# A change to a kernel

A Trainium2 kernel in raw Bass. Each change is traced through the code before it is run; then its result is given, and at the end why.

## The inputs

From the reference program:

~~~python
D_MODEL = 1024
BATCH = 1
SEQ = 256
DEPTH = 2
N_MEM = 256
HEAD_DIM = 64
N_MEM_HEADS = 4
MEM_WIDTH = N_MEM_HEADS * HEAD_DIM
CONV_WIDTH = D_MODEL - MEM_WIDTH
CONV_K = 3
N_Q_HEADS = CONV_WIDTH // HEAD_DIM
N_KV_HEADS = 4
GROUP = N_Q_HEADS // N_KV_HEADS
Q_WIDTH = N_Q_HEADS * HEAD_DIM
KV_WIDTH = N_KV_HEADS * HEAD_DIM
A_PROJ = 3 * CONV_WIDTH + MEM_WIDTH
B_PROJ = Q_WIDTH + MEM_WIDTH
WINDOW = 128
BLOCK = 128
REL_BUCKETS = 32
REL_MAX_DIST = 128
D_FF = ((8 * D_MODEL + 3 * 256 - 1) // (3 * 256)) * 256
N_A = DEPTH // 2
N_B = DEPTH - N_A
EPS = 1e-5
N_MIXERS = 2
N_ML_LAYERS = (DEPTH + 1) // 2
N_NSA_LAYERS = DEPTH // 2
RMS_EPS = 1e-6
LN_EPS = 1e-6
NEG_INF = -1e30
ML_INNER = 2 * D_MODEL
ML_HEADS = 4
ML_DH = ML_INNER // ML_HEADS
ML_CONV = 4
ML_QKV_BLK = 4
ML_NBLK = ML_INNER // ML_QKV_BLK
ML_CHUNK = 64
NSA_HEADS = 16
NSA_GROUPS = 4
NSA_HPG = NSA_HEADS // NSA_GROUPS
NSA_DK = 64
NSA_DV = 64
NSA_INNER = NSA_HEADS * NSA_DV
ROPE_DIM = NSA_DK // 4
def setup_inputs(seed=0):
    out = dict(first_inputs(seed))
    for name, value in second_inputs(seed + 1).items():
        if name != "x":
            out[name + "_2"] = value
    return out
def setup_inputs(seed=0):
    import zlib
    import numpy as np
    out = dict(_drawn_inputs(seed))
    spreads = {}
    factors = {'kv_norm': 3.934,
     'b_sinks': 6.75,
     'mem_norm': 7.967,
     'ml_conv_b_2': 3.077,
     'ml_ln_w_2': 5.395,
     'ml_skip_2': 8.0,
     'nsa_norm_2': 8.0,
     'nsa_b_gate_2': 8.0,
     'nsa_cmp_pe_2': 4.659,
     'final_norm_2': 2.957}
    for name, (base, spread) in spreads.items():
        noise = np.random.default_rng([zlib.crc32(name.encode()), seed]).standard_normal(out[name].shape)
        drawn = base * np.exp(spread * noise) if base else spread * noise
        out[name] = __import__('jax').numpy.asarray(drawn.astype(out[name].dtype))
    for name, factor in factors.items():
        out[name] = (out[name] * factor).astype(out[name].dtype)
    return out
~~~

## The kernel

This version passes the check below. Parts that the changes do not touch are left out, as marked.

~~~python
from contextlib import ExitStack
import numpy as np
import concourse.bass as bass
from concourse import mybir
F32 = mybir.dt.float32
F32R = mybir.dt.float32r
ALU = mybir.AluOpType
ACT = mybir.ActivationFunctionType
AX_X = mybir.AxisListType.X
P = 128
T = 256
D = 1024
KC = D // P
# ... lines 14 to 21 left out
ML_HEADS = 4
ML_CH = 16
ML_SCALE = 512 ** -0.5
NCMP = 15
# ... lines 26 to 39 left out
        self.u, self.n, self.bank, self.free = u, n, bank, free
_units = 0
_chunks = []
def _plan(entries, banks):
    global _units
    out = {}
    for i, e in enumerate(entries):
# ... lines 47 to 50 left out
        bank = banks[len(out) % len(banks)] if isinstance(banks, list) else banks(e)
# ... lines 52 to 71 left out
FG = FC // 2
# ... lines 73 to 85 left out
Z_EARLY = (ML_CH - 2, ML_CH - 1)
Z_LATE = ML_CH - 2
def _ml_bank(e):
# ... lines 89 to 96 stand in the diff
PN = _plan(N_PRE, lambda e: N_BANKS[N_PRE.index(e)])
# ... lines 98 to 105 stand in the diff
Y_FFN0 = 8
Y_B = Y_FFN0 + FG
Y_FFN1 = Y_B + 8
Y_ML = Y_FFN1 + FG
Y_N = Y_ML + ML_CH
# ... lines 111 to 114 left out
BY_HALF = ((0, 0), (1, 0), (0, 1), (1, 1))
# ... lines 116 to 129 left out
def build(nc, xT, x_d, memT, mem_d, stream, cols_d, ident_d, causal_d, bias_d, swamask_d, rope_d, sel_d, bd_d, mlw_d,
          gsel_d, gatew_d, w1_d, w2_d, rows_d, out):
    with ExitStack() as ctx:
        def sem(name):
            return ctx.enter_context(nc.semaphore(name))
# ... lines 135 to 137 left out
        def region(nbytes):
            at = top[0]
            top[0] += (nbytes + 31) // 32 * 32
            assert top[0] <= room, (top[0], room)
            return at
        def place(name, at, shape, dt=F32):
            return nc.alloc_sbuf_tensor_at(name, shape, dt, offset=base + at)
        def own(name, shape, dt=F32):
            n = int(np.prod(shape[1:])) * 4
            return place(name, region(n), shape, dt)
# ... lines 148 to 152 left out
        hxa = place("hxa", hxa_at, [P, KC, 2, T], F32R)
# ... lines 154 to 160 left out
        Rm = place("Rm", rm_at, [P, T])
        partner = place("partner", rm_at, [P, T])
        std_at = region(T * 4)
        cols = own("cols", [P, NCOLS])
        ident = own("ident", [P, P])
# ... lines 166 to 172 stand in the diff
        gain2 = own("gain2", [P, KC])
        mcol = own("mcol", [P, 8])
        mssq, mstd, mrt = mcol[:, 0:2], mcol[:, 2:4], mcol[:, 4:6]
        ssq = own("ssq", [P, 8, 2])
        std2 = own("std2", [P, 8, 2])
# ... lines 178 to 180 left out
        diag = own("diag", [P, 2, P])
        nmax = own("nmax", [P, 2, 6])
        sums = own("sums", [P, 3, 6])
        coef = own("coef", [P, 3, 6])
        esink = own("esink", [P, 2, 4])
# ... lines 186 to 198 stand in the diff
        hxb = place("hxb", C, [P, KC, 2, T], F32R)
# ... lines 200 to 205 stand in the diff
        mv = place("mv", E + 4096, [P, 2, 2, T])
        kb = place("kb", E + 8192, [P, 2, T])
        vb = place("vb", E + 10240, [P, 2, T])
        cu = place("cu", E + 8192, [P, T + 2])
        t_u = place("t_u", E + 9248, [P, T])
# ... lines 211 to 233 left out
        mbd = place("mbd", A + 8192, [P, ML_CH, P])
        bdv = place("bdv", F, [P, ML_CH, P])
        xpad = place("xpad", F + 8192, [P, 4, T + 3])
        gsel = place("gsel", F + 12352, [P, 36])
        cacc = place("cacc", C + 16384, [P, T])
# ... lines 239 to 245 stand in the diff
        g_e = place("g_e", A + 3072, [4, T])
# ... lines 247 to 265 stand in the diff
        h1t = place("h1t", E + 10240, [P, P])
        zs = place("zs", F + 8192, [P, 8, T])
        nq = place("nq", Dr, [P, 8, T])
        nqr = place("nqr", Dr + 8192, [P, 8, T])
        kk = place("kk", E, [P, 4, T])
# ... lines 271 to 289 left out
        ps = ctx.enter_context(nc.psum_tensor("ps", [P, 8, 512], F32))
        def col(name, i=0, n=1, rows=slice(0, P)):
            if name == "final1*ml":
                return gain2[:, i:i + 1]
            a = COLS[name][0] + i
            return cols[rows, a:a + n]
# ... lines 296 to 301 left out
        wh_ready, wl_ready, unit_done, proj_taken = (
# ... lines 303 to 308 left out
        x_turned, ssq_ready, std2_ready, rt2_ready, diag_ready, rrow_made, rrow_ready, x1_ready, out_ready, half_ready, xo_made, last_ready = (
            sem(n) for n in ("x_turned", "ssq_ready", "std2_ready", "rt2_ready", "diag_ready", "rrow_made",
                             "rrow_ready", "x1_ready", "out_ready", "half_ready", "xo_made", "last_ready"))
        xg_ready, ms_ready = sem("xg_ready"), sem("ms_ready")
        hi_ready, lo_ready = sem("hi_ready"), sem("lo_ready")
        swamask_landed = sem("swamask_landed")
        silu_ready, prod_ready, yhi_ready, y_ready, acc_done = (
            sem(n) for n in ("silu_ready", "prod_ready", "yhi_ready", "y_ready", "acc_done"))
        gu_copied, gu_taken, gate_ready, gate_scaled, h_ready = (
            sem(n) for n in ("gu_copied", "gu_taken", "gate_ready", "gate_scaled", "h_ready"))
        scores_ready, rowmax_ready, exp_ready, probs_ready, nsinks_ready = (
            sem(n) for n in ("scores_ready", "rowmax_ready", "exp_ready", "probs_ready", "nsinks_ready"))
        turned, pT_copied, pair_out = (sem(n) for n in ("turned", "pT_copied", "pair_out"))
        conv_ready, xconv_ready, qk_ready, qk_copied, v_done, vmean_ready, skip_ready, mbd_ready, gw8_ready, gw8_zeroed = (
            sem(n) for n in ("conv_ready", "xconv_ready", "qk_ready", "qk_copied", "v_done", "vmean_ready",
# ... lines 324 to 338 stand in the diff
            sem(n) for n in ("n_scored", "n_max", "n_cmax", "n_exp", "n_cexp", "n_coef", "n_sel", "n_win", "n_cmp",
                             "n_turned", "n_copied", "n_out", "n_zeroed"))
        glog_done, glog_copied, glog_turned, glog_ready, gexp_ready = (
            sem(n) for n in ("glog_done", "glog_copied", "glog_turned", "glog_ready", "gexp_ready"))
        blk_ready, h1_sum, h1_silu, h1_turned, h1_ready, cmp_sum, cmp_ready = (
# ... lines 344 to 351 stand in the diff
            return zlo[:, c, :] if c < 8 else zhi[:, c - 8, :]
# ... lines 353 to 360 left out
        class Chain:
            def __init__(self, eng, s):
                self.eng, self.sem, self.n = eng, s, 0
# ... lines 364 to 420 left out
        def _(pe):
            def weights(u):
                pe.wait_ge(wl_ready, u + 1)
# ... lines 424 to 432 left out
            def project_part(s, bank, hx, k0, k1, first=None):
                for k in range(k0, k1):
                    if first is not None:
                        pe.wait_ge(lo_ready, first + k + 1)
                    mm = three(ps[:, bank, 0:T], s % RING, slice(k * P, k * P + P), hx,
                               (slice(None), k, 0), (slice(None), k, 1), start=(k == 0), stop=(k == KC - 1))
                return mm
# ... lines 440 to 462 left out
            def accumulate(u, s, yk, first, last, order=BY_HALF, done=True):
                weights(u)
                for t, half in order:
                    tok = slice(t * P, t * P + P)
                    o = ps[:, 2 * t + half, :]
                    wc = slice(512 * half, 512 * half + 512)
                    pe.matmul(o, y[:, yk, 0, tok], wh[:, s % RING, wc], start=first, stop=False,
                              skip_group_check=True)
                    pe.matmul(o, y[:, yk, 1, tok], wh[:, s % RING, wc], start=False, stop=False,
                              skip_group_check=True)
                    mm = pe.matmul(o, y[:, yk, 0, tok], wl[:, s % RING, wc], start=False, stop=last,
                                   skip_group_check=True)
                    if last and (t, half) != (1, 1):
                        mm.then_inc(acc_done, 1)
                if done:
                    mm.then_inc(unit_done, 1)
# ... lines 479 to 604 left out
            def ffn(plan, f, rnd, y0, hs, row):
# ... lines 606 to 611 left out
                def group(g, i=None):
                    def at(n, per):
# ... lines 614 to 703 left out
            for c in range(ML_CH + 3):
# ... lines 705 to 715 left out
                if c == 3:
                    pe.wait_ge(proj_taken, PM["z", Z_EARLY[1]].n + 1)
                if c >= 3:
                    chunk(c - 3)
            def ml_scores(h):
                pe.wait_ge(qk_copied, 4 * h + 4)
                if h >= 2:
                    pe.wait_ge(ml_weighed, h - 1)
# ... lines 724 to 728 left out
                                   start=(c == 0), stop=(c == 3))
# ... lines 730 to 741 stand in the diff
            pe.wait_ge(gsel_landed, 16)
            pe.matmul(ps[0:36, 3, 0:T], gsel[:], gq[:], start=True, stop=True).then_inc(gsum_ready, 1)
# ... lines 744 to 781 stand in the diff
                        pe.wait_ge(ml_weighed, 3)
                    project(PM["z", c], hxa)
            def ml_out(a, b):
                for c in range(a, b):
                    pe.wait_ge(y_ready, Y_ML + c + 1)
                    u = PM_OUT["out", c]
                    accumulate(u, u, c % 4, c == 0, c == ML_CH - 1)
            ml_rows(0)
# ... lines 790 to 820 stand in the diff
                for t in range(16):
                    for kv in range(2):
                        at = (16 * kv + t) * 4 * NCMP
                        mm = pe.matmul(ps[HD * kv:HD * kv + HD, 1, 0:P], blocks64[:, at:at + HD], w1[:, kv, t, :],
# ... lines 825 to 919 left out
            def n_values(p):
# ... lines 921 to 926 left out
                for step in range(6):
                    for h in range(2):
# ... lines 929 to 932 left out
                        v, moving, at = ((vs[:, 0, gc], pt[:, 0:T], 0), (vs[:, 1, gc], pt[:, T:384], P),
# ... lines 934 to 1001 left out
        def _(act):
# ... lines 1003 to 1008 left out
            def ahead(u):
                if u + AHEAD < UNITS:
                    split(u + AHEAD)
# ... lines 1012 to 1030 left out
            def root_table():
                act.activation(warm, eps[:, 0:1], ACT.Sqrt)
# ... lines 1033 to 1244 left out
            for c in range(ML_CH + 3):
                if c < ML_CH:
                    if c == 0:
# ... lines 1248 to 1251 left out
                        for t in range(2):
                            e = act.activation(std2[:, Q_ML, t:t + 1], ssq[:, Q_ML, t:t + 1], ACT.Sqrt,
                                               bias=eps[:, 1:2], scale=ms[:, t:t + 1])
# ... lines 1255 to 1274 left out
                if c >= 3:
                    b = c - 3
                    act.wait_ge(qk_ready, b + 1)
                    act.activation(mq[:, b, :], ps[:, b % 2, 0:T], ACT.Copy).then_inc(qk_copied, 1)
# ... lines 1279 to 1287 stand in the diff
            act.activation(gq[:], ps[:, 3, 0:T], ACT.Copy).then_inc(gq_copied, 1)
            for c in range(2):
                act.wait_ge(proj_taken, PM["z", c].n + 1)
                act.activation(z_of(c), z_of(c), ACT.Silu).then_inc(silu_ready, 1)
# ... lines 1292 to 1304 stand in the diff
                for c in range(a, b):
                    ahead(PM["z", c].u)
            def gate_silu(a, b):
                for c in range(a, b):
                    act.wait_ge(proj_taken, PM["z", c].n + 1)
# ... lines 1310 to 1350 stand in the diff
            square_sums(Q_NSA, 4)
            root2(Q_NSA, 1)
            for j, e in enumerate(N_PRE):
# ... lines 1354 to 1357 left out
                if j == 9:
                    act.wait_ge(glog_done, 1)
                    act.activation(glog[:], ps[0:48, 4, T:2 * T], ACT.Copy).then_inc(glog_copied, 1)
                if j == 11:
                    act.wait_ge(glog_ready, 1)
                    act.activation(gates[:], gates[:], ACT.Exp, scale=-1.0).then_inc(gexp_ready, 1)
            def n_exps(t):
# ... lines 1365 to 1367 left out
                for st in range(2):
                    o = slice(st * P, st * P + P + st * P)
                    for b in range(2):
                        e = act.activation(nprob[:, t % 3, 384 * b + o.start:384 * b + o.stop],
                                           ps[:, 2 * (t % 2) + b, o], ACT.Exp, scale=-1.0,
                                           bias=nmax[:, t % 2, 2 * b + st:2 * b + st + 1],
                                           accum_out=sums2[:, t // 2 % 2, 4 * (t % 2) + 2 * b + st:
# ... lines 1375 to 1448 left out
            act.activation(std2[:, Q_FINAL2, 0:1], ssq[:, Q_FINAL2, 0:1], ACT.Sqrt, bias=eps[:, 1:2],
                           scale=1.0 / D).then_inc(std2_ready, 1)
# ... lines 1451 to 1456 left out
            act.activation(std2[:, Q_FINAL2, 1:2], ssq[:, Q_FINAL2, 1:2], ACT.Sqrt, bias=ms[:, 1:2],
                           scale=1.0 / D).then_inc(std2_ready, 1)
# ... lines 1459 to 1464 left out
        def _(dve):
            link = Chain(dve, dve_chain)
# ... lines 1467 to 1470 left out
            def ahead(u):
                if u + AHEAD < UNITS:
                    low(u + AHEAD, u + AHEAD + 1)
# ... lines 1474 to 1510 left out
            def take(c, dst, r, scale=None):
                take_from(c.u, c.bank, dst, r, scale)
# ... lines 1513 to 1587 left out
            def ffn(plan, f, q, y0, rnd, u_last, gain, stage, row, between, later=None):
# ... lines 1589 to 1592 left out
                def group(g, i=None):
                    def at(n, per):
# ... lines 1595 to 1714 left out
                    take_a(e)
# ... lines 1716 to 1721 stand in the diff
            ffn(PF0, 0, Q_FFN0, Y_FFN0, 0, PA_OUT["out", 7], "ffn0", 2, ROW_F0, gate_weights)
# ... lines 1723 to 1796 left out
            ahead(PF1["out", FC - 1])
# ... lines 1798 to 1805 stand in the diff
            for c in range(ML_CH + 4):
                if c < ML_CH:
                    xp = xpad[:, c % 4, :]
                    ch = PM["x", c]
# ... lines 1810 to 1849 left out
                if ML_CH < c <= ML_CH + 2:
                    take(PM["z", c - ML_CH - 1], z_of(c - ML_CH - 1), Rm)
            dve.wait_ge(gsum_ready, 1)
            dve.tensor_scalar(g_i[:], ps[0:4, 3, 0:T], col("bif", rows=slice(0, 4)), None, ALU.add)
# ... lines 1854 to 1871 stand in the diff
                w = h_w[:, h % 2, :]
                dve.tensor_scalar(w[:, 0:T], ps[:, 2, 0:T], gcol[:, 0, h:h + 1], 0.0, ALU.add, ALU.min)
                dve.tensor_scalar(w[:, T:T + P], ps[:, 2, P:T], gcol[:, 1, h:h + 1], 0.0, ALU.add, ALU.min)\
                    .then_inc(ml_log_decayed, 1)
            def weigh(h):
                dve.wait_ge(ml_masked, h + 1)
                dve.wait_ge(ml_scored, h + 1)
                dve.scalar_tensor_tensor(out=h_s[:, h % 2, :], in0=ps[:, h % 2, 0:384], scalar=ML_SCALE,
                                         in1=h_w[:, h % 2, 0:384], op0=ALU.mult, op1=ALU.mult).then_inc(ml_weighed, 1)
            def gate_chunks(a, b):
                for c in range(a, b):
                    ahead(PM["z", c].u)
# ... lines 1884 to 1978 stand in the diff
            ahead(PM_OUT["out", ML_CH - 1])
            def rotate():
# ... lines 1981 to 1984 left out
                dve.tensor_tensor(kk[:], kk[:], p4, ALU.add).then_inc(q_roped, 4)
                dve.tensor_tensor(nqr[:, 7, :], nqr[:, 7, :], rope[:, 1, :], ALU.mult)
                link(dve.tensor_tensor(nqr[:, 0, :], nq[:, 0, :], rope[:, 0, :], ALU.mult))
                dve.tensor_tensor(nqr[:, 0, :], nqr[:, 0, :], nqr[:, 7, :], ALU.add).then_inc(q_roped, 1)
# ... lines 1989 to 2034 left out
            def n_maxima(t):
# ... lines 2036 to 2044 left out
                for b in range(2):
                    for st in range(2):
                        sa = ps[:, 2 * (t % 2) + b, st * P:st * P + P + st * P]
                        e = dve.tensor_tensor_reduce(out=sa, in0=sa, in1=causal[:, P - st * P:2 * P], scale=-1.0,
                                                     scalar=-NEG, op0=ALU.add, op1=ALU.min,
                                                     accum_out=nmax[:, t % 2, 2 * b + st:2 * b + st + 1])
# ... lines 2051 to 2156 left out
            def add(p):
# ... lines 2158 to 2175 left out
            for half in range(2):
# ... lines 2177 to 2180 left out
                if half == 0:
                    dve.wait_ge(ssq_ready, 2 * Q_FINAL2 + 2)
                    dve.tensor_scalar(ms[:, 1:2], ms[:, 0:1], 1.0 / D, EPS2, ALU.mult, ALU.add).then_inc(half_ready, 1)
            invert_token(1)
            dve.wait_ge(xo_made, 2)
            dve.tensor_scalar(xo[:, 0:640], xo[:, 0:640], rt2[:, Q_FINAL2, 1:2], None, ALU.mult).then_inc(out_ready, 1)
# ... lines 2187 to 2193 stand in the diff
            pool.dma_start(swamask[:], swamask_d).then_inc(swamask_landed, 16)
            pool.wait_ge(swamask_landed, 16)
            for h in range(12):
                pool.wait_ge(unit_done, PF0["gu", 0, 0] + 8 + 4 * h)
                pool.dma_start(biasm[:, h, :], bias_d[:, h, :]).then_inc(bias_landed, 16)
                pool.wait_ge(bias_landed, 16 * (h + 1))
                nc.gpsimd.tensor_tensor(biasm[:, h, :], biasm[:, h, :], swamask[:], ALU.add).then_inc(bias_ready, 1)
            pool.wait_ge(x_ready, 12)
            pool.dma_start(grow1[:], rows_d[0]).then_inc(grow1_landed, 16)
# ... lines 2203 to 2222 stand in the diff
            pool.dma_start(grow2[:], rows_d[1]).then_inc(grow2_landed, 16)
            def blocks(kv, kc):
# ... lines 2225 to 2321 left out
def lay_out(a):
# ... lines 2323 to 2327 left out
    def col(v):
        return np.asarray(v).reshape(-1, P).T
# ... lines 2330 to 2362 left out
    bias = np.asarray(a["rel_bias"])[bucket].transpose(0, 2, 1)
    inv = f(500000.0) ** (-np.arange(0, 16, 2, dtype=f) / f(16))
    ang = np.arange(T, dtype=f)[:, None] * inv[None, :].astype(f)
    rope = np.zeros((P, 2, T), f)
    rope[:, 0] = 1
    for b in (0, HD):
        for e in range(8):
# ... lines 2370 to 2376 stand in the diff
    w = np.asarray(a["ml_w_v_2"])[0].reshape(ML_CH, 32, 4, 4)
# ... lines 2378 to 2384 left out
    own = np.repeat(np.repeat(np.eye(32, dtype=f), 4, 0), 4, 1)
# ... lines 2386 to 2416 left out
~~~

## The check

Each version is built for the chip and then run in the instruction-level simulator with its race detector on. The run must end, and the outputs must be finite and agree with the reference within bounds. A version can fail by a data race, a semaphore race, a deadlock, NaN or inf, wrong values, a read of memory that it has not written, or a refusal by the build. The simulator fills memory that was never written with NaN and refuses most reads of bytes that still belong to an earlier tile.

## Change 1, to the kernel above

~~~diff
--- before.py
+++ after.py
@@ -89,8 +89,7 @@
     kind, c = e
     if kind == "x":
         return 4 + c % 3
-    return ({Z_EARLY[0]: 3, Z_EARLY[1]: 7, Z_LATE - 2: 0, Z_LATE - 1: 5}.get(c)
-            if c >= Z_LATE - 2 else 5 + c if c < 2 else 4 if c == 3 else (5, 3)[c % 2])
+    return {0: 5, 1: 6, 2: 5, Z_LATE - 2: 0, Z_EARLY[0]: 3, Z_EARLY[1]: 7}.get(c, (3, 4)[c % 2])
 PM = _plan([("x", c) for c in range(3)] + [("z", c) for c in Z_EARLY] + [("x", c) for c in range(3, ML_CH)]
            + [("z", c) for c in range(Z_LATE)], _ml_bank)
 PM_OUT = _plan([("out", c) for c in range(ML_CH)], [])
@@ -98,8 +97,9 @@
 PN.update(_plan(_flat(N_FILL), lambda e: 6 if e == ("z", 0) else 7))
 PN_OUT = _plan(OUT_ORDER, [])
 UNITS = _units
-Z_BEFORE = [(4, 5), (6, 8), (9, 10), (11, 14)]
+Z_BEFORE = [(4, 5), (6, 8), (9, 10), (11, 12)]
 Z_BEHIND = [(5, 6), (8, 9), (10, 11), (14, 14)]
+Z_LAST = (12, 14)
 PAIRS = [("mem", 0, c) for c in range(2)] + [("swa", 0, c) for c in range(6)] + [("mem", 1, c) for c in range(2)]
 PAIRS_A, PAIRS_B = (0, 2), (2, 10)
 Y_A_SLOTS = [0, 1, 2, 3, 4, 6, 5, 7]
@@ -166,7 +166,7 @@
         ones = own("ones", [P, P])
         causal = own("causal", [P, 2 * P])
         rope = own("rope", [P, 2, T])
-        sel4 = own("sel4", [36, 4, P])
+        sel4 = own("sel4", [P, 4, P], F32R)
         w2 = own("w2", [P, 2, HD])
         eps = own("eps", [P, 4])
         warm = eps[:, 3:4]
@@ -186,13 +186,15 @@
         gates = own("gates", [P, 2, 48])
         gcol = own("gcol", [P, 2, 4])
         vmean = own("vmean", [P, 2])
+        emcol = own("emcol", [P, 2, 4])
+        hcol = own("hcol", [P, ML_HEADS, 5, 2])
         gwh = own("gwh", [P, KC, 48], F32R)
         gwl = own("gwl", [P, KC, 48], F32R)
         A = region(16384)
         B = region(16384)
         C = region(17792)
         Dr = region(16384)
-        E = region(16384)
+        E = region(16512)
         F = region(12 * 384 * 4)
         y = place("y", A, [P, 8, 2, T], F32R)
         ajunk = place("ajunk", A, [P, D])
@@ -200,6 +202,7 @@
         mem = place("mem", Dr + 8192, [P, KC, T])
         hxm = place("hxm", B, [P, KC, 2, T], F32R)
         gatew = place("gatew", E + 13824, [P, KC, 48])
+        sel_raw = place("sel_raw", E + 8192, [P, 4, P])
         memx = place("memx", C, [P, 2, D])
         qm = place("qm", Dr, [P, 8, T])
         mk = place("mk", E, [P, 2, 2, T])
@@ -239,7 +242,7 @@
         xconv = place("xconv", B, [P, ML_CH, T])
         mq = place("mq", C, [P, ML_CH, T])
         skipx = place("skipx", Dr, [P, ML_CH, T])
-        mvt = place("mvt", E, [P, 2, ML_CH * P])
+        mvt = place("mvt", E, [P, 2, ML_HEADS, 516])
         g_f = place("g_f", A, [4, T])
         g_i = place("g_i", A + 1024, [4, T])
         g_n = place("g_n", A + 2048, [4, T])
@@ -247,19 +250,15 @@
         g_F = place("g_F", A + 4096, [4, T])
         g_g = place("g_g", A + 5120, [4, T])
         g_M = place("g_M", A + 6144, [4, T])
-        g_em = place("g_em", A + 7168, [36, T])
+        gt = place("gt", A + 7168, [36, T])
         h_s = place("h_s", A + 8192, [P, 2, 384])
-        h_em = place("h_em", A + 8192 + 3072, [P, 2, T])
-        h_r = place("h_r", A + 8192 + 5120, [P, T])
-        h_a = place("h_a", A + 8192 + 6144, [P, T])
-        h_t = place("h_t", A + 8192 + 7168, [P, T])
-        h_sq = place("h_sq", F, [P, 4, T])
+        mrow = place("mrow", A + 8192 + 3072, [P, T], F32R)
+        h_n = place("h_n", F, [P, 2, 512])
         h_w = place("h_w", F + 4096, [P, 2, 512])
         zlo = place("zlo", xsq_at, [P, 8, T])
         zhi = place("zhi", F + 8192, [P, 8, T])
         zpre = place("zpre", F + 16384, [P, 2, T])
         gq = place("gq", A, [P, T])
-        h_p = place("h_p", std_at, [P, T])
         w1 = place("w1", B, [P, 2, 16, P])
         blocks64 = place("blocks64", F, [P, 32 * 4 * NCMP + 4])
         blk = blocks64[:, 0:32 * 4 * NCMP].rearrange("p (v t g c) -> p v t g c", v=2, t=16, g=4)
@@ -324,15 +323,15 @@
                              "skip_ready", "mbd_ready", "gw8_ready", "gw8_zeroed"))
         gsel_landed = sem("gsel_landed")
         gq_copied = sem("gq_copied")
-        gsum_ready, g_negabs, g_ln, g_ready, g_m, g_em_ready, g_turned, gcol_ready = (
-            sem(n) for n in ("gsum_ready", "g_negabs", "g_ln", "g_ready", "g_m", "g_em_ready", "g_turned",
-                             "gcol_ready"))
-        ml_scored, ml_rows_made, ml_rows_copied, ml_log_decayed, ml_decayed, ml_masked, ml_weighed, v_centred = (
-            sem(n) for n in ("ml_scored", "ml_rows_made", "ml_rows_copied", "ml_log_decayed", "ml_decayed",
-                             "ml_masked", "ml_weighed", "v_centred"))
-        ml_summed, ml_den_ready, ml_squared, ml_parted, ml_part_copied, ml_sq_summed, ml_var_ready, ml_std_ready, ml_normed, ml_done = (
-            sem(n) for n in ("ml_summed", "ml_den_ready", "ml_squared", "ml_parted", "ml_part_copied", "ml_sq_summed", "ml_var_ready",
-                             "ml_std_ready", "ml_normed", "ml_done"))
+        gsum_ready, g_negabs, g_ln, g_ready, g_m, em_ready, g_turned, gcol_ready, ones_set = (
+            sem(n) for n in ("gsum_ready", "g_negabs", "g_ln", "g_ready", "g_m", "em_ready", "g_turned",
+                             "gcol_ready", "ones_set"))
+        ml_scored, ml_rows_made, ml_log_decayed, ml_decayed, ml_masked, ml_weighed, v_centred = (
+            sem(n) for n in ("ml_scored", "ml_rows_made", "ml_log_decayed", "ml_decayed", "ml_masked", "ml_weighed",
+                             "v_centred"))
+        ml_summed, ml_squared, ml_var_ready, ml_std_ready, ml_coef_ready, ml_scaled, ml_den_ready, ml_turned, ml_done = (
+            sem(n) for n in ("ml_summed", "ml_squared", "ml_var_ready", "ml_std_ready", "ml_coef_ready",
+                             "ml_first_scaled", "ml_second_scaled", "ml_turned", "ml_done"))
         partners_zeroed, k_partners, q_partner, q_cos, q_sin, q_roped = (
             sem(n) for n in ("partners_zeroed", "k_partners", "q_partner", "q_cos", "q_sin", "q_roped"))
         n_scored, n_max, n_cmax, n_exp, n_cexp, n_coef, n_sel, n_win, n_cmp, n_turned, n_copied, n_out, n_zeroed = (
@@ -344,8 +343,16 @@
             sem(n) for n in ("blk_ready", "h1_sum", "h1_silu", "h1_turned", "h1_ready", "cmp_sum", "cmp_ready"))
         z_tanh, z_silu, cs_made = (sem(n) for n in ("z_tanh", "z_silu", "cs_made"))
         dve_chain, act_chain, out_stored = sem("dve_chain"), sem("act_chain"), sem("out_stored")
-        def em_of(h):
-            return ps[:, (7, 3)[h], 0:T] if h < 2 else ps[:, 4, T:2 * T]
+        def head_sums(t):
+            if t == 0:
+                return ps[:, 5:7, 0:T]
+            return ps[:].rearrange("p b c -> p (b c)")[:, 6 * 512 + T:7 * 512 + T].rearrange("p (f c) -> p f c", f=2)
+        def by_halves(tile):
+            return tile.rearrange("p (f c) -> p f c", f=2)
+        def head_values(st, h):
+            return mvt[:, st, h, :].rearrange("p (f c) -> p f c", f=2)[:, :, 0:T]
+        def turned_chunk(c):
+            return ps[:, (5, 7)[c // 2], c % 2 * T:c % 2 * T + T]
         def z_of(c):
             if c < 2:
                 return zpre[:, c, :]
@@ -730,12 +737,8 @@
                 mm.then_inc(ml_scored, 1)
             def ml_rows(h):
                 if h >= 1:
-                    pe.wait_ge(ml_rows_copied, h)
                     pe.wait_ge(ml_log_decayed, h)
-                if h >= 2:
-                    pe.wait_ge(ml_var_ready, h - 1)
-                pe.matmul(ps[:, 2, 0:T], sel4[0:4, h, :], g_M[:], start=True, stop=True)
-                pe.matmul(em_of(h), sel4[32:36, h, :], g_em[32:36, :], start=True, stop=True).then_inc(ml_rows_made, 1)
+                pe.matmul(ps[:, 2, 0:T], sel4[:, h, :], mrow[:], start=True, stop=True).then_inc(ml_rows_made, 1)
             pe.wait_ge(qk_copied, ML_CH)
             ml_scores(0)
             pe.wait_ge(gq_copied, 1)
@@ -744,38 +747,38 @@
             ml_scores(1)
             project(PM["z", 2], hxa)
             project(PM["z", 3], hxa)
+            pe.wait_ge(v_centred, ML_HEADS)
+            pe.wait_ge(proj_taken, PM["z", 1].n + 1)
             pe.wait_ge(g_ready, 1)
             for st in range(2):
-                mm = pe.transpose(ps[:, 3, T + 4 * st:T + 4 * st + 4], g_g[0:4, st * P:st * P + P], ident[0:4, 0:4])
+                mm = pe.transpose(ps[:, 6, 36 * st:36 * st + 36], gt[:, st * P:st * P + P], ident[0:36, 0:36])
             mm.then_inc(g_turned, 1)
-            pe.wait_ge(v_centred, ML_HEADS)
-            pe.wait_ge(g_em_ready, 1)
+            pe.wait_ge(g_m, 1)
             def ml_values(h):
                 pe.wait_ge(ml_weighed, h + 1)
-                pe.wait_ge(v_centred, h + 1)
-                if 1 <= h < ML_HEADS - 1:
-                    pe.wait_ge(ml_rows_copied, h + 2)
-                if h >= 1:
-                    pe.wait_ge(ml_normed, h)
+                if h == 0:
+                    pe.wait_ge(ones_set, 1)
+                    pe.wait_ge(gcol_ready, 1)
+                    pe.wait_ge(em_ready, 1)
+                    pe.wait_ge(proj_taken, PM["z", 2].n + 1)
+                else:
+                    pe.wait_ge(ml_done, 4 * h)
                 s = h_s[:, h % 2, :]
-                pe.matmul(ps[:, 4, 0:T], ones[:], s[:, 0:T], start=True, stop=False)
-                pe.matmul(ps[:, 4, P:T], ones[:], s[:, T:T + P], start=False, stop=True)
+                first, second = mvt[:, 0, h, :], mvt[:, 1, h, :]
+                pe.matmul(ps[:, 5, 0:T + 2], s[:, 0:P], first[:, 0:T + 2], start=True, stop=True)
+                pe.matmul(ps[:, 6, 0:T], s[:, 0:P], first[:, T + 2:2 * T + 2], start=True, stop=True)
+                pe.matmul(ps[:, 7, 0:T + 2], s[:, P:T], first[:, 0:T + 2], start=True, stop=False)
+                pe.matmul(ps[:, 7, 0:T + 2], s[:, T:T + P], second[:, 0:T + 2], start=False, stop=True)
+                pe.matmul(ps[:, 6, T:2 * T], s[:, P:T], first[:, T + 2:2 * T + 2], start=True, stop=False)
+                pe.matmul(ps[:, 6, T:2 * T], s[:, T:T + P], second[:, T + 2:2 * T + 2], start=False, stop=True)\
+                    .then_inc(ml_summed, 1)
+            def ml_turn(h):
+                pe.wait_ge(ml_scaled, h + 1)
                 for c in range(4):
-                    o = 6 + c // 2
-                    a = c % 2 * T
-                    v = slice((4 * h + c) * P, (4 * h + c) * P + P)
-                    pe.matmul(ps[:, o, a:a + T], mvt[:, 0, v], s[:, 0:T], start=True, stop=False)
-                    mm = pe.matmul(ps[:, o, a + P:a + T], mvt[:, 1, v], s[:, T:T + P], start=False, stop=True)
-                mm.then_inc(ml_summed, 1)
-            def ml_part(h):
-                pe.wait_ge(ml_den_ready, h + 1)
-                pe.wait_ge(ml_squared, h + 1)
-                for c in range(4):
-                    mm = pe.matmul(ps[32 * c:32 * c + 32, 4, T:2 * T], ones[:, 0:32], h_sq[:, c, :], start=True, stop=True)
-                mm.then_inc(ml_parted, 1)
-            def ml_var(h):
-                pe.wait_ge(ml_part_copied, h + 1)
-                pe.matmul(ps[:, 4, T:2 * T], ones[:], h_p[:], start=True, stop=True).then_inc(ml_sq_summed, 1)
+                    for t in range(2):
+                        at = (c if t == 0 else (c + 2) % 4) * P
+                        mm = pe.transpose(turned_chunk(c)[:, t * P:t * P + P], h_n[:, t, at:at + P], ident[:])
+                mm.then_inc(ml_turned, 1)
             def gate_chunks(a, b):
                 for c in range(a, b):
                     if c == Z_LATE - 2:
@@ -790,31 +793,22 @@
             for h in range(ML_HEADS):
                 if 0 < h < ML_HEADS - 1:
                     ml_scores(h + 1)
+                    ml_turn(h - 1)
                 if h == 0:
                     gate_chunks(*Z_BEFORE[h])
                 if h + 1 < ML_HEADS:
                     ml_rows(h + 1)
                 if h >= 1:
                     gate_chunks(*Z_BEFORE[h])
+                if h == ML_HEADS - 1:
+                    ml_turn(h - 1)
+                    gate_chunks(*Z_LAST)
                 ml_values(h)
-                if h < ML_HEADS - 1:
-                    z = PM["z", Z_BEHIND[h][0]]
-                    pe.wait_ge(proj_taken, z.free)
-                    if h == 0:
-                        pe.wait_ge(ml_rows_copied, 2)
-                    weights(z.u)
-                    project_part(z.u, z.bank, hxa, 0, 5)
-                    ml_part(h)
-                    project_part(z.u, z.bank, hxa, 5, KC).then_inc(unit_done, 1)
-                else:
-                    u = PM_OUT["out", 0]
-                    pe.wait_ge(proj_taken, PM["z", Z_LATE - 1].n + 1)
-                    pe.wait_ge(y_ready, Y_ML + 1)
-                    accumulate(u, u, 0, True, False, [(0, 0), (0, 1)], False)
-                    ml_part(h)
-                    accumulate(u, u, 0, True, False, [(1, 0), (1, 1)])
-                ml_var(h)
-            ml_out(1, ML_CH)
+                gate_chunks(*Z_BEHIND[h])
+            pe.wait_ge(proj_taken, PM["z", Z_LATE - 2].n + 1)
+            ml_out(0, 2)
+            ml_turn(ML_HEADS - 1)
+            ml_out(2, ML_CH)
             def compress():
                 pe.wait_ge(w1_landed, 16)
                 pe.wait_ge(blk_ready, 4)
@@ -1279,9 +1273,8 @@
                     if b % 4 == 3:
                         act.wait_ge(v_done, b + 1)
                         for st in range(2):
-                            act.activation(mvt[:, st, 512 * (b // 4):512 * (b // 4) + 512], ps[:, (2, 7)[st], :],
-                                           ACT.Copy, scale=-1.0 / 512, accum_out=vmean[:, st:st + 1])\
-                                .then_inc(vmean_ready, 1)
+                            act.activation(head_values(st, b // 4), by_halves(ps[:, (2, 7)[st], :]), ACT.Copy,
+                                           scale=-1.0 / 512, accum_out=vmean[:, st:st + 1]).then_inc(vmean_ready, 1)
                     act.activation(skipx[:, b, :], xconv[:, b, :], ACT.Copy, scale=col("skip", b))\
                         .then_inc(skip_ready, 1)
             act.wait_ge(v_done, ML_CH)
@@ -1292,13 +1285,12 @@
             act.wait_ge(g_negabs, 1)
             link(act.activation(g_e[:], g_n[:], ACT.Exp))
             act.activation(g_e[:], g_e[:], ACT.Ln, bias=eps[0:4, 2:3]).then_inc(g_ln, 1)
-            act.wait_ge(g_m, 1)
-            act.activation(g_em[32:36, :], g_n[:], ACT.Exp, scale=-1.0).then_inc(g_em_ready, 1)
+            act.wait_ge(gcol_ready, 1)
+            act.activation(emcol[:], ps[:, 6, 0:72].rearrange("p (s h) -> p s h", s=2)[:, :, 32:36], ACT.Exp,
+                           scale=-1.0).then_inc(em_ready, 1)
             ahead(PM["z", 2].u)
             ahead(PM["z", 3].u)
             def decays(h):
-                act.wait_ge(ml_rows_made, h + 1)
-                act.activation(h_em[:, h % 2, :], em_of(h), ACT.Copy).then_inc(ml_rows_copied, 1)
                 act.wait_ge(ml_log_decayed, h + 1)
                 act.activation(h_w[:, h % 2, 0:384], h_w[:, h % 2, 0:384], ACT.Exp).then_inc(ml_decayed, 1)
             def gate_chunks(a, b):
@@ -1310,41 +1302,51 @@
                     act.activation(z_of(c), z_of(c), ACT.Silu).then_inc(silu_ready, 1)
             def gate_high(c):
                 high(z_of(c), c % 4, M_ML + c)
+            def squares(h):
+                if h >= 1:
+                    act.wait_ge(ml_turned, h)
+                act.wait_ge(ml_den_ready, h + 1)
+                for t in range(2):
+                    act.activation(by_halves(h_n[:, t, :]), head_sums(t), ACT.Square,
+                                   accum_out=hcol[:, h, 0, t:t + 1]).then_inc(ml_squared, 1)
+            def scale(h):
+                act.wait_ge(ml_var_ready, h + 1)
+                act.activation(hcol[:, h, 3, :], hcol[:, h, 2, :], ACT.Sqrt, bias=eps[:, 1:2]).then_inc(ml_std_ready, 1)
+                act.wait_ge(ml_coef_ready, h + 1)
+                for t in range(2):
+                    e = act.activation(by_halves(h_n[:, t, :]), head_sums(t), ACT.Copy, scale=hcol[:, h, 4, t:t + 1])
+                e.then_inc(ml_scaled, 1)
             decays(0)
-            for h in range(ML_HEADS):
+            for h in range(ML_HEADS - 1):
                 if h == 0:
                     gate_chunks(*Z_BEFORE[h])
-                if h + 1 < ML_HEADS:
-                    decays(h + 1)
+                decays(h + 1)
                 if h >= 1:
                     gate_chunks(*Z_BEFORE[h])
                 if h == 1:
                     for c in range(2):
                         gate_high(c)
-                act.wait_ge(ml_summed, h + 1)
-                if h >= 1:
-                    act.wait_ge(ml_done, h)
-                for b in range(2):
-                    e = act.activation(h_sq[:, 2 * b:2 * b + 2, :], ps[:, 6 + b, :], ACT.Square)
-                e.then_inc(ml_squared, 1)
+                root_table()
+                squares(h)
                 gate_chunks(*Z_BEHIND[h])
-                if h == ML_HEADS - 1:
-                    gate_silu(2, 4)
-                act.wait_ge(ml_parted, h + 1)
-                act.activation(h_p[:], ps[:, 4, T:2 * T], ACT.Copy).then_inc(ml_part_copied, 1)
-                if h == ML_HEADS - 1:
-                    ahead(PM_OUT["out", 0])
-                    for c in range(1, 6):
-                        gate_silu(3 * c + (c == 1), min(3 * c + 3, ML_CH))
-                        gate_high(c + 1)
-                        if c < 5:
-                            ahead(PM_OUT["out", c])
-                act.wait_ge(ml_var_ready, h + 1)
-                act.activation(h_t[:], h_t[:], ACT.Sqrt, bias=eps[:, 1:2]).then_inc(ml_std_ready, 1)
-            ahead(PM_OUT["out", 5])
-            for c in range(6, ML_CH):
-                if c + 1 < ML_CH:
-                    gate_high(c + 1)
+                scale(h)
+            ahead(PM["z", 11].u)
+            gate_silu(2, 5)
+            ahead(PM["z", 12].u)
+            gate_silu(5, 9)
+            gate_high(2)
+            ahead(PM["z", 13].u)
+            gate_silu(9, ML_CH)
+            gate_high(3)
+            root_table()
+            squares(ML_HEADS - 1)
+            ahead(PM_OUT["out", 0])
+            scale(ML_HEADS - 1)
+            ahead(PM_OUT["out", 1])
+            for c in range(4, ML_CH):
+                ahead(PM_OUT["out", c - 2])
+                gate_high(c)
+            for c in range(ML_CH - 2, ML_CH):
                 ahead(PM_OUT["out", c])
             root_table()
             highs(hxa, "nsa", 7, 4, TURNED)
@@ -1716,6 +1718,7 @@
             attend(*PAIRS_A, PA, A_FILL, take_a, PA_OUT)
             def gate_weights():
                 dve.wait_ge(consts_landed, 16 * 5)
+                dve.tensor_copy(sel4[:], sel_raw[:])
                 link(dve.tensor_copy(gwh[:], gatew[:]))
                 dve.tensor_tensor(gwl[:], gatew[:], gwh[:].bitcast(F32), ALU.subtract).then_inc(gw_ready, 1)
             dve.wait_ge(x_landed, 16)
@@ -1798,8 +1801,8 @@
             def centre(h):
                 for st in range(2):
                     dve.wait_ge(vmean_ready, 2 * h + st + 1)
-                    v = mvt[:, st, 512 * h:512 * h + 512]
-                    e = dve.tensor_scalar(v, ps[:, (2, 7)[st], :], vmean[:, st:st + 1], None, ALU.add)
+                    e = dve.tensor_scalar(head_values(st, h), by_halves(ps[:, (2, 7)[st], :]), vmean[:, st:st + 1],
+                                          None, ALU.add)
                 e.then_inc(v_centred, 1)
             for b in range(4):
                 dve.memset(xpad[:, b, 0:3], 0.0)
@@ -1854,18 +1857,22 @@
             link(dve.tensor_scalar(g_f[:], ps[32:36, 3, 0:T], col("bif", rows=slice(32, 36)), None, ALU.add))
             link(dve.tensor_scalar(g_n[:], g_f[:], -1.0, None, ALU.mult))
             dve.tensor_tensor(g_n[:], g_n[:], g_f[:], ALU.min).then_inc(g_negabs, 1)
+            dve.memset(mrow[:].bitcast(F32), 0.0)
+            link(dve.memset(gt[:], 0.0))
             dve.wait_ge(g_ln, 1)
             link(dve.tensor_scalar(g_n[:], g_f[:], 0.0, None, ALU.min))
             link(dve.memset(g_f[:], 1.0))
             link(dve.tensor_tensor(g_n[:], g_n[:], g_e[:], ALU.subtract))
             link(dve.tensor_tensor_scan(g_F[:], g_f[:], g_n[:], 0.0, ALU.mult, ALU.add))
-            dve.tensor_tensor(g_g[:], g_i[:], g_F[:], ALU.subtract).then_inc(g_ready, 1)
-            dve.wait_ge(g_ready, 1)
-            link(dve.tensor_tensor_scan(g_M[:], g_g[:], g_g[:], 0.0, ALU.max, ALU.max))
-            link(dve.tensor_tensor(g_n[:], g_F[:], g_M[:], ALU.add))
-            dve.tensor_scalar(g_M[:], g_M[:], -1.0, None, ALU.mult).then_inc(g_m, 1)
+            link(dve.tensor_tensor(gt[0:4, :], g_i[:], g_F[:], ALU.subtract))
+            link(dve.tensor_tensor_scan(g_M[:], gt[0:4, :], gt[0:4, :], 0.0, ALU.max, ALU.max))
+            dve.tensor_tensor(gt[32:36, :], g_F[:], g_M[:], ALU.add).then_inc(g_ready, 1)
+            link(dve.tensor_scalar(mrow[0:4, :], g_M[:], -1.0, None, ALU.mult))
+            dve.scalar_tensor_tensor(out=mrow[32:36, :], in0=g_M[:], scalar=-1.0, in1=mrow[0:4, :].bitcast(F32),
+                                     op0=ALU.mult, op1=ALU.subtract).then_inc(g_m, 1)
             dve.wait_ge(g_turned, 1)
-            dve.tensor_copy(gcol[:], ps[:, 3, T:T + 8].rearrange("p (s h) -> p s h", s=2)).then_inc(gcol_ready, 1)
+            dve.tensor_copy(gcol[:], ps[:, 6, 0:72].rearrange("p (s h) -> p s h", s=2)[:, :, 0:4])\
+                .then_inc(gcol_ready, 1)
             dve.wait_ge(gcol_ready, 1)
             def decays(h):
                 dve.wait_ge(ml_rows_made, h + 1)
@@ -1884,95 +1891,93 @@
                     take(PM["z", c], z_of(c), Rm)
             def gate(c):
                 dve.wait_ge(silu_ready, S_ML + c + 1)
-                if c % 4 == 0:
-                    dve.wait_ge(ml_done, c // 4 + 1)
+                dve.wait_ge(ml_done, c + 1)
                 dve.tensor_tensor(z_of(c), z_of(c), skipx[:, c, :], ALU.mult).then_inc(prod_ready, 1)
             def gate_low(c):
                 low_part(z_of(c), c % 4, Y_ML + c)
-            def gated(a, b):
-                for c in range(a, b):
-                    if c < ML_CH:
-                        gate(c)
-                    gate_low(c - 1)
-                    ahead(PM_OUT["out", c - 2])
+            def denominator(h):
+                dve.wait_ge(em_ready, 1)
+                dve.wait_ge(ml_summed, h + 1)
+                d, r = hcol[:, h, 2, :], hcol[:, h, 1, :]
+                sums_of = ps[:, 5:8:2, T]
+                link(dve.tensor_tensor(d, sums_of, emcol[:, :, h], ALU.max))
+                dve.scalar_tensor_tensor(out=d, in0=sums_of, scalar=-1.0, in1=d, op0=ALU.mult, op1=ALU.max)\
+                    .then_inc(ml_den_ready, 1)
+                dve.wait_ge(ml_den_ready, h + 1)
+                link(dve.reciprocal(r, d))
+            def variance(h):
+                dve.wait_ge(ml_squared, 2 * h + 2)
+                r, v = hcol[:, h, 1, :], hcol[:, h, 2, :]
+                link(dve.scalar_tensor_tensor(out=v, in0=hcol[:, h, 0, :], scalar=1.0 / 512, in1=r, op0=ALU.mult,
+                                              op1=ALU.mult))
+                dve.tensor_tensor(v, v, r, ALU.mult).then_inc(ml_var_ready, 1)
+            def coefs(h):
+                dve.wait_ge(ml_std_ready, h + 1)
+                k = hcol[:, h, 4, :]
+                link(dve.reciprocal(k, hcol[:, h, 3, :]))
+                dve.tensor_tensor(k, k, hcol[:, h, 1, :], ALU.mult).then_inc(ml_coef_ready, 1)
             def add_skip(h):
-                dve.wait_ge(ml_normed, h + 1)
+                dve.wait_ge(ml_turned, h + 1)
                 dve.wait_ge(skip_ready, ML_CH)
-                xc = skipx[:, 4 * h:4 * h + 4, :]
-                dve.tensor_tensor(xc, xc, h_sq[:], ALU.add).then_inc(ml_done, 1)
-            def denominator(h):
-                dve.wait_ge(ml_rows_copied, h + 1)
-                dve.wait_ge(ml_summed, h + 1)
-                link(dve.tensor_tensor(h_a[:], ps[:, 4, 0:T], h_em[:, h % 2, :], ALU.max))
-                e = dve.scalar_tensor_tensor(out=h_a[:], in0=ps[:, 4, 0:T], scalar=-1.0, in1=h_a[:],
-                                             op0=ALU.mult, op1=ALU.max)
-                e.then_inc(ml_den_ready, 1)
+                for c in range(4):
+                    xc = skipx[:, 4 * h + c, :]
+                    dve.scalar_tensor_tensor(out=xc, in0=turned_chunk(c), scalar=col("lnw", 4 * h + c), in1=xc,
+                                             op0=ALU.mult, op1=ALU.add).then_inc(ml_done, 1)
+            def behind(h, c):
+                denominator(h)
+                ahead(PM["z", c].u)
+                variance(h)
+                coefs(h)
+                take(PM["z", c], z_of(c), Rm)
             take(PM["z", 2], z_of(2), Rm)
             decays(0)
             ahead(PM["z", 2].u)
             take(PM["z", 3], z_of(3), Rm)
             weigh(0)
             ahead(PM["z", 3].u)
-            for h in range(ML_HEADS):
-                if h == 0:
-                    gate_chunks(*Z_BEFORE[h])
-                if h + 1 < ML_HEADS:
-                    decays(h + 1)
-                if h == 2:
-                    denominator(h)
-                if 1 <= h < ML_HEADS - 1:
-                    gate_chunks(*Z_BEFORE[h])
-                if h == ML_HEADS - 1:
-                    z0 = Z_BEFORE[h][0]
-                    ahead(PM["z", z0].u)
-                if h == 1:
-                    gate(0)
-                    gate(1)
-                if h == 2:
-                    gate_low(0)
-                    gate_low(1)
-                if h + 1 < ML_HEADS:
-                    weigh(h + 1)
-                if h != 2:
-                    denominator(h)
-                if h == ML_HEADS - 1:
-                    ahead(PM["z", z0 + 1].u)
-                dve.wait_ge(ml_den_ready, h + 1)
-                link(dve.reciprocal(h_r[:], h_a[:]))
-                gate_chunks(*Z_BEHIND[h])
-                if h == ML_HEADS - 1:
-                    ahead(PM["z", z0 + 2].u)
-                    gate(2)
-                    gate(3)
-                    gate_low(2)
-                    ahead(PM_OUT["out", 0])
-                    ahead(PM_OUT["out", 1])
-                dve.wait_ge(ml_sq_summed, h + 1)
-                link(dve.scalar_tensor_tensor(out=h_t[:], in0=ps[:, 4, T:2 * T], scalar=1.0 / (32 * 512), in1=h_r[:],
-                                              op0=ALU.mult, op1=ALU.mult))
-                dve.tensor_tensor(h_t[:], h_t[:], h_r[:], ALU.mult).then_inc(ml_var_ready, 1)
-                if h == ML_HEADS - 1:
-                    gated(4, 8)
-                dve.wait_ge(ml_std_ready, h + 1)
-                link(dve.reciprocal(h_a[:], h_t[:]))
-                if h == ML_HEADS - 1:
-                    gated(8, 9)
-                link(dve.tensor_tensor(h_a[:], h_a[:], h_r[:], ALU.mult))
-                for c in range(4):
-                    if h == ML_HEADS - 1 and c == 2:
-                        gated(9, 11)
-                    e = dve.scalar_tensor_tensor(out=h_sq[:, c, :], in0=ps[:, 6 + c // 2, c % 2 * T:c % 2 * T + T],
-                                                 scalar=col("lnw", 4 * h + c), in1=h_a[:], op0=ALU.mult,
-                                                 op1=ALU.mult)
-                e.then_inc(ml_normed, 1)
-                if h == 2:
-                    for c in range(*Z_BEFORE[h + 1]):
-                        if c == Z_BEFORE[h + 1][1] - 1:
-                            add_skip(h)
-                        take(PM["z", c], z_of(c), Rm)
-            gated(11, 12)
-            add_skip(ML_HEADS - 1)
-            gated(12, ML_CH + 1)
+            gate_chunks(4, 5)
+            decays(1)
+            weigh(1)
+            behind(0, 5)
+            add_skip(0)
+            decays(2)
+            gate_chunks(6, 8)
+            gate(0)
+            gate(1)
+            weigh(2)
+            behind(1, 8)
+            add_skip(1)
+            decays(3)
+            gate_low(0)
+            gate_low(1)
+            gate_chunks(9, 10)
+            weigh(3)
+            behind(2, 10)
+            gate_chunks(11, 12)
+            add_skip(2)
+            gate(2)
+            gate_chunks(12, 13)
+            gate(3)
+            gate_low(2)
+            gate_chunks(13, 14)
+            gate_low(3)
+            gate(4)
+            gate(5)
+            denominator(3)
+            ahead(PM_OUT["out", 0])
+            variance(3)
+            gate(6)
+            coefs(3)
+            gate(7)
+            ahead(PM_OUT["out", 1])
+            for c in range(4, ML_CH):
+                ahead(PM_OUT["out", c - 2])
+                gate_low(c)
+                if c == 6:
+                    add_skip(3)
+                if c + 4 < ML_CH:
+                    gate(c + 4)
+            ahead(PM_OUT["out", ML_CH - 2])
             dve.wait_ge(x1_ready, 2)
             residual(4, PM_OUT["out", ML_CH - 1])
             lows_turned(hxa, "nsa", 7, TURNED)
@@ -2187,7 +2192,7 @@
         @block.gpsimd
         def _(pool):
             pool.wait_ge(unit_done, PF0["gu", 0, 0])
-            for dst, src in ((causal[:], causal_d), (rope[:], rope_d), (sel4[:], sel_d),
+            for dst, src in ((causal[:], causal_d), (rope[:], rope_d), (sel_raw[:], sel_d),
                              (w2[:], w2_d), (gatew[:], gatew_d)):
                 pool.dma_start(dst, src).then_inc(consts_landed, 16)
             pool.wait_ge(lo_ready, 8)
@@ -2203,20 +2208,14 @@
             pool.dma_start(mlw[:], mlw_d).then_inc(mlw_landed, 16)
             pool.dma_start(bdv[:], bd_d).then_inc(bd_landed, 16)
             nc.gpsimd.memset(gw8[:], 0.0).then_inc(gw8_zeroed, 1)
+            nc.gpsimd.memset(mvt[:, :, :, T:T + 2], 1.0).then_inc(ones_set, 1)
             pool.wait_ge(ssq_ready, 2 * Q_ML + 2)
             pool.dma_start(gsel[:], gsel_d).then_inc(gsel_landed, 16)
-            def skip(h):
-                pool.wait_ge(skip_ready, ML_CH)
-                pool.wait_ge(ml_normed, h + 1)
-                xc = skipx[:, 4 * h:4 * h + 4, :]
-                nc.gpsimd.tensor_tensor(xc, xc, h_sq[:], ALU.add).then_inc(ml_done, 1)
             for h in range(ML_HEADS):
                 pool.wait_ge(ml_decayed, h + 1)
                 d = h_w[:, h % 2, :].rearrange("p (i c) -> p i c", c=T)[:, :, 0:P]
                 nc.gpsimd.affine_select(out=d, in_=d, compare_op=ALU.is_ge, fill=0.0, base=0,
                                         pattern=[[0, 2], [1, P]], channel_multiplier=-1).then_inc(ml_masked, 1)
-                if 1 <= h < ML_HEADS - 1:
-                    skip(h - 1)
             pool.wait_ge(prod_ready, M_N)
             pool.dma_start(w1[:], w1_d).then_inc(w1_landed, 16)
             pool.wait_ge(x_ready, 20)
@@ -2370,7 +2369,7 @@
             rope[b + e, 0] = rope[b + 8 + e, 0] = np.cos(ang[:, e])
             rope[b + e, 1] = -np.sin(ang[:, e])
             rope[b + 8 + e, 1] = np.sin(ang[:, e])
-    sel = np.zeros((36, 4, P), f)
+    sel = np.zeros((P, 4, P), f)
     for h in range(4):
         sel[h, h] = sel[32 + h, h] = 1
     bd = np.zeros((P, ML_CH, P), f)
~~~

### Trace

1. Hunks in order.
 - `_ml_bank`: z banks become z0→5, z1→6, z2→5, z12→0, z14→3, z15→7, otherwise odd→4, even→3. `Z_LAST` (12,14) is new.
 - `sel4` is now [P,4,P] F32R, filled from `sel_raw` at E+8192. `emcol` and `hcol` are new. E grows to 16512.
 - `mvt` becomes [P,2,4,516]. `gt` replaces `g_em`. `mrow` sits at A+11264, `h_n` at F.
 - Semaphores: `em_ready`, `ones_set`, `ml_coef_ready`, `ml_scaled`, `ml_turned` are new.
 - PE: `ml_rows` is one F32R matmul. Values come out token-major in banks 5, 6, 7, then `ml_turn` transposes into 5 and 7.
 - ACT: `squares`, `scale`. DVE: small-column statistics, `add_skip` per chunk. Pool: ones memset, no `skip`. Host: `sel` has P rows.

2. Space. The new own bytes are 32 for `emcol`, 160 for `hcol`, 128 for E; `sel4` keeps 2048 bytes per partition. That is 320 bytes, and `room` is in left-out lines. `mvt` is 2·4·516·4 = 16512 bytes, exactly E.

3. Does the 516 layout agree everywhere? `head_values` splits it as 2×258 and keeps 0:256 of each, so columns 0..255 and 258..513. Pool fills 256:258. PE reads `first[:, 0:T + 2]` (values and ones) and `first[:, T + 2:2 * T + 2]` (258..513). It agrees, and `pe.wait_ge(ones_set, 1)` covers the ones.

4. Is `mrow` fully written and numerically whole? DVE memsets all 128 rows, then writes rows 0:4 with rounded -M and rows 32:36 with -M minus that rounded value. `sel` has 1 at h and 32+h, so the sum is the high plus the low part. The `link` precedes the read of `mrow[0:4]`; the later instruction increments `g_m`, which PE awaits. Both inputs of each operation start in quadrant 0. The memset goes through a `bitcast(F32)`; whether the builder objects for an F32R operand, the Trainium skill does not say. `mrow` lies over `mbd`, whose PE readers precede the `gsum_ready` matmul on the in-order PE.

5. `sel_raw`, E+8192..10240: DMA starts after `unit_done` of the first FFN0 unit, and `sel4` is copied after `consts_landed` reaches 80, all five transfers. `gatew` starts at E+13824, so there is no overlap. `cu` shares these bytes, but layer A's work precedes FFN0's first unit. Other FFN0 uses of E are in left-out lines.

6. Gate columns. `gt` is zeroed on 36 rows, then 0:4 and 32:36 are filled, with `g_ready` on the last write. The transposes write bank 6 columns 0:72 after `proj_taken` for z1. DVE reads and raises `gcol_ready`; ACT awaits it before reading bank 6, so the engines do not collide. PE awaits `gcol_ready` and `em_ready` before the values overwrite bank 6.

7. Accumulation in bank 6. The 0:256 group is start and stop in one matmul; later the 256:512 group starts. Clearing bits then harms nothing, as the first group is finished (the Trainium skill's PSUM page says `first_mm` clears bits, not data). Bank 7's two matmuls run consecutively, and so do those of bank 6's second group.

8. Is the token-1 half order right? `head_sums(1)` begins at bank 6 column 256 (dims 256..511), then bank 7 columns 0:256 (dims 0..255). `h_n[:,1,:]` is swapped; `(c + 2) % 4` for t=1 undoes it: c=0 reads column 256, which is dims 0..127. The sums at column T of banks 5 and 7 are tokens 0 and 1. Correct.

9. Statistics. d = max(sum, em), then max(-sum, d). v = sumsq/512·r·r, k = r/sqrt(v+eps). Values are centred, so the mean is zero. `ml_squared` rises 2 per head, and the wait is 2h+2. Chained operations are linked. `squares` awaits `ml_den_ready`, so ACT does not read banks 5 and 7 beside DVE. `lnw` is now applied per partition after the transpose, correctly.

10. WAR on `h_n` and banks. `squares(1)` awaits `ml_turned` 1. `ml_turn(h)` awaits `ml_scaled` h+1, after ACT's last bank read. `ml_values(h)` awaits `ml_done` 4h, four per `add_skip`. For `h_s[0]`, `weigh(2)` awaits `ml_scored` 3, issued on PE after `ml_values(0)`; matmuls complete in order.

11. z banks. z2 (5) follows z0 and z3 (4) follows x15. z4 goes to bank 3 after `g_ready`, which implies DVE read the gate sums. Then z5(4), z6(3), z7(4), z8(3), z9(4), z10(3), z11(4), z13(4) alternate. z12 in bank 0 keeps the `ml_weighed` 3 wait. Values(0) awaits z2 taken (bank 5) and `v_centred` 4 (bank 7).

12. Deadlock, trips 0 and 1. PE: z4, rows(1), values(0), z5, scores(2), turn(0). ACT: decays(1), squares(0), ahead z5, scale(0). DVE: decays(1), weigh(1), denominator(0), ahead z5, variance, coefs, take z5, add_skip(0), decays(2). PE needs only `ml_weighed` 1 for values(0), then z5 without the scale; turn(0) follows scale(0). Each wait looks backwards.

13. Last trip. PE: z11, turn(2), z12, z13, values(3). ACT: silu 2..4, ahead z12, silu 5..8, high(2), ahead z13, silu 9..15, high(3), squares(3). DVE: take z11, add_skip(2), gate(2), z12, gate(3), low(2), z13, low(3), gates 4 and 5, denominator(3). low(3) needs high(3), which needs z13 taken, already earlier on DVE. No cycle.

14. Output tail. out 0 and 1 use banks 0..3: z12 taken, scores and rows read, z10 taken before z12. turn(3) then waits for scale(3), whose coefs precede DVE's `c = 4` trip. add_skip(3) comes at c=6, while gate(12) comes at c=8 with `ml_done` 13. Every unit gets one `ahead`: ACT 0, 1, 2..13, 14, 15; DVE 0, 1, 2..13, 14 and the kept 15.

15. Pool memset into E: its place follows the `mlw` and `bdv` transfers, the latter into the bytes of F. FFN1's lines are partly left out, so its use of E cannot be decided. Y slots 0..3 cover A to A+8192, dead gate buffers by then, and miss `mrow`.

16. Forecast: values, orders and banks agree. The riskiest new access is the token-1 cross-bank read, closed by `ml_den_ready` and the `(c + 2) % 4` index. Residual risks are the early Pool memset into E and the F32R memset. A pass is expected.

Verdict before the run: it passes the check (chance of passing: 75 in 100).

### Result

The version passed the check. It also gave the right result on a Trainium2 chip.

## Why change 1 passed

A near version failed with a data race:

~~~text
PsumBankConflict: PSUM bank conflict (core 0): DVE READ(ps) and the earlier PE WRITE(ps) both use PSUM bank 2, partitions 0-31, and nothing orders them: the earlier instruction is PE instruction #3962 and engine DVE is only synchronized with PE instructions through #3961.
Prior Instruction I-3838 :  PE Matmult wait:S[g_m]>=1 out=[dt.float32@ps_set+1024:[[4096, 128], [1, 256]]] in=[dt.float32r@mrow_140_set:[[256, 128], [1, 256]], dt.float32r@sel4_66_set:[[512, 128], [1, 128]]] start_tensor_calc=True stop_tensor_calc=True tile_size=(128, 128) tile_position=(0, 0)  update:S[ml_rows_made]++1
[cut]
~~~

From that version to this one (the hunks that bear on the fault; 10 others are left out):

~~~diff
--- before.py
+++ after.py
@@ -749,7 +749,8 @@
             project(PM["z", 3], hxa)
             pe.wait_ge(v_centred, ML_HEADS)
+            pe.wait_ge(proj_taken, PM["z", 1].n + 1)
             pe.wait_ge(g_ready, 1)
             for st in range(2):
-                mm = pe.transpose(ps[:, 2, T + 36 * st:T + 36 * st + 36], gt[:, st * P:st * P + P], ident[0:36, 0:36])
+                mm = pe.transpose(ps[:, 6, 36 * st:36 * st + 36], gt[:, st * P:st * P + P], ident[0:36, 0:36])
             mm.then_inc(g_turned, 1)
             pe.wait_ge(g_m, 1)
@@ -758,4 +759,7 @@
                 if h == 0:
                     pe.wait_ge(ones_set, 1)
+                    pe.wait_ge(gcol_ready, 1)
+                    pe.wait_ge(em_ready, 1)
+                    pe.wait_ge(proj_taken, PM["z", 2].n + 1)
                 else:
                     pe.wait_ge(ml_done, 4 * h)
@@ -1284,6 +1286,6 @@
             link(act.activation(g_e[:], g_n[:], ACT.Exp))
             act.activation(g_e[:], g_e[:], ACT.Ln, bias=eps[0:4, 2:3]).then_inc(g_ln, 1)
-            act.wait_ge(g_turned, 1)
-            act.activation(emcol[:], ps[:, 2, T:T + 72].rearrange("p (s h) -> p s h", s=2)[:, :, 32:36], ACT.Exp,
+            act.wait_ge(gcol_ready, 1)
+            act.activation(emcol[:], ps[:, 6, 0:72].rearrange("p (s h) -> p s h", s=2)[:, :, 32:36], ACT.Exp,
                            scale=-1.0).then_inc(em_ready, 1)
             ahead(PM["z", 2].u)
@@ -1869,5 +1872,5 @@
                                      op0=ALU.mult, op1=ALU.subtract).then_inc(g_m, 1)
             dve.wait_ge(g_turned, 1)
-            dve.tensor_copy(gcol[:], ps[:, 2, T:T + 72].rearrange("p (s h) -> p s h", s=2)[:, :, 0:4])\
+            dve.tensor_copy(gcol[:], ps[:, 6, 0:72].rearrange("p (s h) -> p s h", s=2)[:, :, 0:4])\
                 .then_inc(gcol_ready, 1)
             dve.wait_ge(gcol_ready, 1)
~~~

The easiest place to break is the small gate transpose whose result DVE and ACT read from PSUM. In the near version it wrote `ps[:, 2, T + 36 * st:...]`. After it, PE awaited only `g_m` and issued `ml_rows(0)` into `ps[:, 2, 0:T]`.

The message prints that matmul: it waits `g_m`, writes `ps_set+1024` (bank 2) and updates `ml_rows_made`. DVE was synchronized with PE only through #3961, the instruction just before #3962. The DVE read is not printed. Likely it is the `gcol` copy after `dve.wait_ge(g_turned, 1)`, since g_turned is raised by that transpose. Different columns do not help: the Trainium skill's PSUM page states the collision rule by bank and quadrant, and the message applies it.

This version puts the transpose in `ps[:, 6, 36 * st:36 * st + 36]`, after `pe.wait_ge(proj_taken, PM["z", 1].n + 1)`. So `ml_rows(0)` in bank 2 no longer meets the readers. PE's next write to bank 6, in `ml_values(0)`, awaits `gcol_ready` and `em_ready`. ACT awaits `gcol_ready` rather than `g_turned`, so it does not read the bank beside DVE.

The trace in hindsight. The forecast was right. Step 6 decided it: it names bank 6, the DVE-then-ACT order and the two waits before `ml_values(0)`. It does not name the `ml_rows(0)` write to bank 2.

Step 5 is false in "after `unit_done` of the first FFN0 unit". The count `PF0["gu", 0, 0]` is met once the units before that one are done, as units count from 0 and `weights(u)` awaits u + 1.

Step 12 is false in "PE needs only `ml_weighed` 1 for values(0)". There are five waits: `ml_weighed`, `ones_set`, `gcol_ready`, `em_ready` and `proj_taken` for z2.

The pass settles the F32R memset, `room`, and the early Pool memset for this check. Steps 2, 4, 5 and 15 rested partly on left-out lines.

To carry over. When a small transpose result is placed in a PSUM bank, find PE's next write anywhere in that bank, at other columns too, and check that it awaits every engine still reading the result.
